# A change to a kernel

A Trainium2 kernel in raw Bass. Each change is traced through the code before it is run; then its result is given, and at the end why.

## The inputs

From the reference program:

~~~python
D_MODEL = 1024
BATCH = 1
SEQ = 256
DEPTH = 1
DEC_BATCH = 1
DEC_SEQ = 1024
PAST_LEN = 512
GRID_W = 64
HEAD_DIM = 64
ATTN_SCALE = HEAD_DIM ** -0.5
EPS = 1e-6
NA_HEADS = 8
NA_WIDTH = NA_HEADS * HEAD_DIM
NA_KH = 8
NA_KW = 16
NA_QCB = 16
NA_KCB = 32
NA_NCB = GRID_W // NA_QCB
WA_Q_HEADS = 8
WA_KV_HEADS = 2
WA_GROUP = WA_Q_HEADS // WA_KV_HEADS
WA_WIDTH = WA_Q_HEADS * HEAD_DIM
WA_KV_WIDTH = WA_KV_HEADS * HEAD_DIM
WINDOW = 128
WA_BLOCK = 128
ROPE_HALF = HEAD_DIM // 2
ROPE_BASE = 10000.0
IN_SPLITS = (NA_WIDTH, NA_WIDTH, NA_WIDTH, NA_WIDTH,
             WA_WIDTH, WA_KV_WIDTH, WA_KV_WIDTH, WA_WIDTH,
             D_MODEL, D_MODEL)
D_IN = 4 * NA_WIDTH + 2 * WA_WIDTH + 2 * WA_KV_WIDTH + 2 * D_MODEL
kernel_name = "hybrid_natten_swa_diffusion_step"
_drawn_inputs = setup_inputs
def setup_inputs(seed: int = 0) -> dict:
    key = jax.random.key(seed)
    ks = jax.random.split(key, 20)
    f32 = jnp.float32
    nrm = lambda k, shp, s: jax.random.normal(k, shp, f32) * s
    return {
        "x_prompt": nrm(ks[0], (BATCH, SEQ, D_MODEL), 1.0),
        "x_sample": nrm(ks[1], (DEC_BATCH, DEC_SEQ, D_MODEL), 1.0),
        "cache_a_k": nrm(ks[2], (DEC_BATCH, DEPTH, PAST_LEN, NA_HEADS, HEAD_DIM), 1.0),
        "cache_a_v": nrm(ks[3], (DEC_BATCH, DEPTH, PAST_LEN, NA_HEADS, HEAD_DIM), 1.0),
        "cache_b_k": nrm(ks[4], (DEC_BATCH, DEPTH, PAST_LEN, WA_KV_HEADS, HEAD_DIM), 1.0),
        "cache_b_v": nrm(ks[5], (DEC_BATCH, DEPTH, PAST_LEN, WA_KV_HEADS, HEAD_DIM), 1.0),
        "c": nrm(ks[6], (DEC_BATCH, D_MODEL), 1.0),
        "c_ctx": nrm(ks[7], (D_MODEL,), 1.0),
        "w_ada": nrm(ks[8], (DEPTH, D_MODEL, 3 * D_MODEL), D_MODEL ** -0.5),
        "b_ada": nrm(ks[9], (DEPTH, 3 * D_MODEL), 0.02),
        "w_in": nrm(ks[10], (DEPTH, D_MODEL, D_IN), D_MODEL ** -0.5),
        "rpb_a": nrm(ks[11], (DEPTH, NA_HEADS, 2 * NA_KH - 1, 2 * NA_KW - 1), 0.1),
        "sink_b": nrm(ks[12], (DEPTH, WA_Q_HEADS), 0.5),
        "w_br_a": nrm(ks[13], (DEPTH, NA_WIDTH, D_MODEL), NA_WIDTH ** -0.5),
        "w_br_b": nrm(ks[14], (DEPTH, WA_WIDTH, D_MODEL), WA_WIDTH ** -0.5),
        "w_out": nrm(ks[15], (DEPTH, D_MODEL, D_MODEL), D_MODEL ** -0.5),
        "final_norm_g": 1.0 + nrm(ks[16], (D_MODEL,), 0.02),
    }
def setup_inputs(seed=0):
    import zlib
    import numpy as np
    out = dict(_drawn_inputs(seed))
    spreads = {}
    factors = {'cache_a_k': 3.364,
     'cache_a_v': 3.015,
     'cache_b_k': 3.808,
     'cache_b_v': 3.406,
     'rpb_a': 64.0,
     'sink_b': 28.856,
     'final_norm_g': 8.197}
    for name, (base, spread) in spreads.items():
        noise = np.random.default_rng([zlib.crc32(name.encode()), seed]).standard_normal(out[name].shape)
        drawn = base * np.exp(spread * noise) if base else spread * noise
        out[name] = __import__('jax').numpy.asarray(drawn.astype(out[name].dtype))
    for name, factor in factors.items():
        out[name] = (out[name] * factor).astype(out[name].dtype)
    return out
~~~

## The kernel

This version passes the check below. Parts that the changes do not touch are left out, as marked.

~~~python
from contextlib import ExitStack
import numpy as np
import concourse.bass as bass
from concourse import mybir
F32 = mybir.dt.float32
F32R = mybir.dt.float32r
F16 = mybir.dt.float16
UP = 32768.0
HALF_UP = 16384.0
SUM_DOWN = 2.0 ** -24
SQUARE_DOWN = 2.0 ** -16
LEAST = 1e-13
# ... lines 13 to 15 left out
P = 128
D = 1024
KD = D // P
LAT, PROMPT = 1024, 256
TOK = LAT + PROMPT
# ... lines 21 to 23 left out
ROWS = LAT // GRID_W
NA_HEADS, NA_KH, NA_KW = 8, 8, 16
# ... lines 26 to 33 left out
PAIRS = 4
# ... lines 35 to 45 left out
UNITS = [UNITS9] * (PAIRS - 1) + [UNITS10] * (PAIRS + 1)
UNIT0 = [sum(len(u) for u in UNITS[:p]) for p in range(2 * PAIRS + 1)]
ENDS = [[max(i for i, u in enumerate(units) if u[0] == b) + 1 for b in range(3)] for units in UNITS]
STEPS = 9
# ... lines 50 to 63 left out
def split_mm(eng, out, lhs, rhs, n_k, first=0, last=None):
    for k in range(first, n_k if last is None else last):
        for i, (a, b) in enumerate(((0, 0), (0, 1), (1, 0))):
            mm = eng.matmul(out, lhs(a, k), rhs(b, k), start=(k == 0 and i == 0), stop=(k == n_k - 1 and i == 2))
    return mm
def front(nc, io, block, left, right, right_later, ident, scol, hm, hm_raw, wv, wkb, wt, wraw, craw, w_in, w_hi, w_lo, most):
    def sem(name):
        return nc.alloc_semaphore(name=name)
# ... lines 72 to 75 left out
    cos, sin, raw, swp, rot = (right_later[n] for n in ("cos", "sin", "raw", "swp", "rot"))
# ... lines 77 to 92 left out
    HW = VH * HD // 2
# ... lines 94 to 100 left out
    COLS = 2 * P
# ... lines 102 to 264 left out
    def _(pe):
        def modulation(k):
            pe.wait_ge(slab_in[k % RING], 16 * (k // RING + 1))
            for b in range(KD):
                r = slice(32 * (b % 4), 32 * (b % 4) + 32)
                mm = pe.matmul(mod_ps[r, 0:COLS], cpad[:, b, :], slab(k)[:, b, :], start=(b < 4), stop=(b >= 4))
            mm.then_inc(mod_mm, 1)
        def columns(k):
# ... lines 273 to 275 left out
            for half in range(2):
                c0 = 4 * k + 2 * half
                mm = pe.matmul(k_ps[:, c0:c0 + 2], rows[k][:, half * P:(half + 1) * P], sel, start=True, stop=True)
            mm.then_inc(mod_col, 1)
        def transposed(i):
# ... lines 281 to 284 left out
            for t in range(XG[g][1]):
                mm = pe.transpose(turned(i)[:, t * P:(t + 1) * P], x(g)[:, t, k * P:(k + 1) * P], ident[:, :])
            mm.then_inc(xt_done, 1)
        def first_values(k, tiles):
            pe.wait_ge(lo_done, k + 1)
            pe.wait_ge(wv_lo, k // 2 + 1)
            for t in tiles:
                for i, (a, b) in enumerate(((0, 0), (0, 1), (1, 0))):
                    mm = pe.matmul(v_ps[:, t, 0:HW], hm[:, a, k, t * P:(t + 1) * P], wv[:, b, k, 0:HW],
# ... lines 294 to 296 left out
        def keys_chunk(g, k):
# ... lines 298 to 302 left out
            for i, (a, b) in enumerate(((0, 0), (0, 1), (1, 0))):
                mm = pe.matmul(k_ps[:, 0:n], wkb[:, a, k * P:(k + 1) * P], hm[:, b, k, t0:t0 + n],
# ... lines 305 to 307 left out
        def value_unit(u):
# ... lines 309 to 311 left out
            for m, (k0, nk) in enumerate(VK):
                if u == FIRST_TILES:
                    pe.wait_ge(wv_lo, KD // 2 + m + 1)
                mm = split_mm(pe, v_ps[:, u % 4, 0:HW], lambda a, k: hm[:, a, k, t * P:(t + 1) * P],
                              lambda b, k: wv[:, b, k, n * HW:(n + 1) * HW], KD, k0, k0 + nk)
            mm.then_inc(mm_done, 1)
        def gate_sum():
            pe.wait_ge(const_set, 7)
            pe.wait_ge(h_done, len(CHUNK))
            for c in range(2):
                for s in range(2):
                    if c == 0:
                        pe.wait_ge(g_lo, s + 1)
                    for part, g in enumerate((gacc_hi[:, s, :], gacc_lo[:, s, :])):
                        mm = pe.matmul(t_ps[0:2, c, :], pick_r[:, 2 * s:2 * s + 2], g[:, c * 512:(c + 1) * 512],
# ... lines 327 to 628 left out
def pairs(nc, io, block, hm, ident, wt, wraw, craw, w_in, w_hi, w_lo, tiles, own, counts, earlier_stage, branch, earlier_sums=None, f=None):
    A = branch == "a"
    def sem(name):
        return nc.alloc_semaphore(name=f"{name}_{branch}")
    q1, q2, kk, kc, ost, otmp = (tiles[n] for n in ("q1", "q2", "kk", "kc", "ost", "otmp"))
# ... lines 634 to 647 left out
    ph, pl, xh, xl = (tiles[n] for n in ("ph", "pl", "xh", "xl"))
# ... lines 649 to 654 left out
    else:
        band, raw, swp, cos, sin = (own[n] for n in ("band", "raw", "swp", "cos", "sin"))
# ... lines 657 to 688 left out
     pv_done, ot_done, o_done, d_done, g_done, proj_done, xa, xd, m1_done, den_done) = (counts[n] for n in COUNTS)
    g_out = [counts["g_out0"], counts["g_out1"]]
    xh_in, xl_in = [counts["xh_in0"], counts["xh_in1"]], [counts["xl_in0"], counts["xl_in1"]]
    v_in, o_out, x_used = sem("v_in"), sem("o_out"), sem("x_used")
# ... lines 693 to 757 left out
    def weighted(pe, p, s):
# ... lines 759 to 783 left out
        for i, (v, probs, c0, nb) in enumerate(work):
            for part in range(2):
                mm = pe.matmul(o_ps[:, n % 2, c0 * P:(c0 + nb) * P], v.rearrange("p a c -> p (a c)"), probs(part),
# ... lines 787 to 789 left out
        if not A and (p, s) == MAXIMA_AT:
            pe.wait_ge(scale, SCALED + 3)
            mm = pe.transpose(f_ps[0:3, 0:P], mx3[:, 0:3], ident[:, :])
        if not A and (p, s) == SPREAD_AT:
            pe.wait_ge(scale, SCALED + 5)
            mm = pe.matmul(f_ps[:, 0:3], ones[0:3, :], mx3[0:3, 4:7], start=True, stop=True)
        mm.then_inc(pv_done, 1)
    def low_half(act, p, s):
        pb = p + base
        act.wait_ge(pv_done, pb * STEPS + s + 1)
        act.wait_ge(o_done, pb * STEPS + s)
        cols = 4 * P if s == 0 else 2 * P
# ... lines 802 to 805 left out
    def add_halves(dve, p, s):
        pb = p + base
        dve.wait_ge(ot_done, pb * STEPS + s + 1)
        bank = o_ps[:, (pb * STEPS + s) % 2, :]
        if s == 0:
            if not A:
                dve.wait_ge(o_out_a, PAIRS * 16)
            dve.wait_ge(o_out, p * (O_STORES * 16))
        if s == 0:
            for h in range(2):
                c = slice(2 * h * P, 2 * (h + 1) * P)
                last = dve.tensor_tensor(ost[HD * h:HD * h + HD, LAT:TOK], bank[0:HD, c], otmp[0:HD, c], ALU.add)
            last.then_inc(o_done, 1)
        elif A:
            h, j = (s - 1) // 4, (s - 1) % 4
            dst = grid(ost[HD * h:HD * h + HD, :], 0, ROWS, 2 * CW * j, 2 * CW).rearrange("p r (t c) -> p t r c", t=2)
            dve.tensor_tensor(dst, bank[0:HD, 0:2 * P].rearrange("p (t r c) -> p t r c", t=2, c=CW),
                              otmp[0:HD, 0:2 * P].rearrange("p (t r c) -> p t r c", t=2, c=CW), ALU.add
                              ).then_inc(o_done, 1)
        else:
            for t in range(2):
                last = dve.tensor_tensor(ost[HD * t:HD * t + HD, (s - 1) * P:s * P],
                                         bank[0:HD, t * P:(t + 1) * P], otmp[0:HD, t * P:(t + 1) * P], ALU.add)
            last.then_inc(o_done, 1)
# ... lines 830 to 972 left out
    def _(pe):
        def body(p, last):
            pb = p + base
            def project(n, p=p, k0=0, k1=KD):
# ... lines 977 to 985 left out
                mm = split_mm(pe, s_ps[:, bank, 0:tn], lambda a, k: tile(i, a, k),
# ... lines 987 to 989 left out
            def unit(u):
# ... lines 991 to 996 left out
                mm = split_mm(pe, d_ps[:, (UNIT0[pb] + u) % 2, 0:n], lambda a, k: tile(i, a, k), lambda b, k: hm[:, b, k, t0:t0 + n], KD)
                mm.then_inc(d_done, 1)
            def score(s, t, out, rhs, head=None):
# ... lines 1000 to 1005 left out
                cols = lambda ap: ap[..., q0:q0 + P]
                pe.matmul(out, cols(q1[:, h, :]), rhs(h, slice(0, P)), start=True, stop=False)
                return pe.matmul(out, cols(q2[:, h, :]), rhs(h, slice(0, P)), start=False, stop=True)
            def scores(s):
# ... lines 1010 to 1025 left out
                if s > 0 and not A:
# ... lines 1027 to 1032 left out
                    for out, keys, t in work:
                        r = slice(HD * t, HD * t + HD)
                        mm = pe.matmul(out, q2[r, t, q0], keys[r], start=False, stop=True)
                    mm.then_inc(s_done, 1)
                    return
                for t in range(2):
                    if s == 0:
                        for head in range(2):
                            mm = score(s, t, prompt_scores(t, head), lambda h, r: kk[r, h, LAT:TOK], head)
# ... lines 1042 to 1044 left out
                    mm = score(s, t, near_bank(s, t), lambda h, r: kk[r, h, near])
# ... lines 1046 to 1080 left out
    def _(act):
# ... lines 1082 to 1086 left out
        def body(p, last):
# ... lines 1088 to 1102 left out
            def projected(n, p=p):
# ... lines 1104 to 1107 left out
                if A and n < 3:
# ... lines 1109 to 1111 left out
                    act.activation(by_column(q1[0:HD, 1, :], g), rows(bank[HD:P, :], g), ACT.Copy, scale=sign).then_inc(xa, 1)
                elif A:
                    act.activation(by_column(kk[0:HD, 0, :], g), rows(bank[0:HD, :], g), ACT.Copy).then_inc(xa, 1)
                else:
# ... lines 1116 to 1119 left out
                    act.activation((rot if g == 2 else raw)[:, 0:tn], bank, ACT.Copy, scale=QSCALE).then_inc(r_raw, 1)
# ... lines 1121 to 1129 left out
            def exps(s):
                for t in range(2):
# ... lines 1132 to 1135 left out
                    if s == 0:
                        for h in range(2):
# ... lines 1138 to 1140 left out
                            if h == 1:
                                ex.then_inc(exp_done, 1)
# ... lines 1143 to 1148 left out
                    act.activation(probs_run(s, t, pb * STEPS + s), scores_run(s, t), ACT.Exp, bias=mx[:, t:t + 1], scale=-1.0,
                                   accum_out=den[:, t:t + 1]).then_inc(exp_done, 1)
# ... lines 1151 to 1168 left out
            def gate_out(u):
                b, t0, n = UNITS[pb][u]
                slot = GATE_SLOT[UNIT0[pb] + u]
                act.wait_ge(g_done, UNIT0[pb] + u + 1)
                act.dma_start(io["gates_d"][pb * GPP + b, :, t0:t0 + n], gst[:, slot, 0:n]).then_inc(g_out[slot], 16)
            def gate(u):
# ... lines 1175 to 1177 left out
                act.wait_ge(d_done, before + 1)
# ... lines 1179 to 1181 left out
                act.activation(gst[:, slot, 0:n], d_ps[:, before % 2, 0:n], ACT.Tanh, scale=0.5
                               ).then_inc(tanh_done if is_silu(pb, u) else g_done, 1)
# ... lines 1184 to 1190 left out
            def silu_square(u):
# ... lines 1192 to 1197 left out
                act.wait_ge(g_done, before + 1)
                act.activation(junk[:, 0:n], gst[:, GATE_SLOT[before], 0:n], ACT.Square, scale=SQUARE_DOWN,
                               accum_out=vmax[:, at:at + 1]).then_inc(sq_sum, 1)
            def tile_high(n):
                i = SPLITS[n][0]
                act.wait_ge(w_in, (p * TILES + BEFORE + n + 1) * 16)
                if A:
                    sem, value = [(proj_done, p * NG + 3), (proj_done, p * NG + 6), (d_done, UNIT0[pb] + ENDS[pb][0]),
                                  (d_done, UNIT0[pb] + ENDS[pb][1]), (d_done, UNIT0[pb] + ENDS[pb][2])][n]
                else:
                    sem, value = [(d_done, UNIT0[pb]), (d_done, UNIT0[pb] + ENDS[pb][0]), (proj_done, proj0 + p * NG + 3),
                                  (d_done, UNIT0[pb] + ENDS[pb][1 if last else 2])][n]
                act.wait_ge(sem, value)
                if last and n >= 2:
                    act.wait_ge(scale, SCALED + FACTORS)
                    act.activation(f["wb"][n - 2][:, 0, :], wraw[:, :], ACT.Copy, scale=f["fac"][:, OF_BRANCH]).then_inc(w_hi, 1)
# ... lines 1214 to 1240 left out
            for s in range(STEPS):
                if s >= 2 + BEHIND:
                    low_half(act, p, s - 2 - BEHIND)
                if not A and p == 0 and s == ROOT_AT:
                    act.wait_ge(scale, SCALED + 2)
                    act.activation(mx3[:, 0:3], mx3[:, 0:3], ACT.Sqrt).then_inc(scale, 1)
# ... lines 1247 to 1252 stand in the diff
                if s == 0 and UNITS_AHEAD:
                    gate(0)
                    gate_out(0)
                gate(s + UNITS_AHEAD)
# ... lines 1257 to 1268 left out
            if last:
# ... lines 1270 to 1276 left out
            if not A:
                act.wait_ge(o_done, pb * STEPS + STEPS - 1)
                act.dma_start(io["o_d"][pb, :, 0:LAT - P], ost[:, 0:LAT - P]).then_inc(o_out, 16)
            low_half(act, p, STEPS - 1)
            act.wait_ge(o_done, (pb + 1) * STEPS)
            t0 = 0 if A else LAT - P
            act.dma_start(io["o_d"][pb, :, t0:TOK], ost[:, t0:TOK]).then_inc(o_out, 16)
        turns(act, body)
    @block.vector
    def _(dve):
# ... lines 1287 to 1293 left out
        def body(p, last):
# ... lines 1295 to 1297 left out
            def split_keys():
                for h in range(2):
                    r0, r1 = HD * h, HD * (1 - h)
                    dve.wait_ge(ckh, loads(p) * 2 + h + 1)
                    dve.scalar_tensor_tensor(out=kc[r1:r1 + HD, h, :], in0=craw[r0:r0 + HD, 0:PAST],
                                             scalar=QSCALE if A else 1.0, in1=kc[r0:r0 + HD, h, :].bitcast(F32),
                                             op0=ALU.mult, op1=ALU.subtract).then_inc(c_split, 1)
# ... lines 1305 to 1327 left out
            def projected(n, p=p):
# ... lines 1329 to 1344 left out
                elif A and n < 3:
# ... lines 1346 to 1353 left out
                    dve.tensor_tensor(by_column(q2[HD:P, 1, :], g), rows(bank[HD:P, :], g),
                                      by_column(q1[HD:P, 1, :], g).bitcast(F32),
                                      ALU.subtract).then_inc(x_used, 1)
                elif A:
# ... lines 1358 to 1363 left out
                    for h in range(2):
                        r = slice(h * HD, (h + 1) * HD)
                        last = dve.tensor_tensor(by_column(kk[(1 - h) * HD:(2 - h) * HD, h, :], g), rows(bank[r, :], g),
                                                 by_column(kk[r, h, :], g).bitcast(F32), ALU.subtract)
                    last.then_inc(x_used, 1)
                else:
                    dve.wait_ge(r_raw, p * 3 + n + 1)
                    if g < 2:
                        dve.wait_ge(const_in, 48)
                        dve.wait_ge(x_used, p * NG + n)
                        dve.tensor_tensor(rot[:, :], raw[:, :], cos[:, tok], ALU.mult).then_inc(r_cos, 1)
                        dve.stream_shuffle(swp[:, :], raw[:, :], SWAP16).then_inc(r_swp, 1)
# ... lines 1376 to 1385 left out
                    for h in range(2):
                        r = slice(h * HD, (h + 1) * HD)
                        last = dve.tensor_tensor(q2[r, h, tok], rot[r, 0:tn], q1[r, h, tok].bitcast(F32), ALU.subtract)
# ... lines 1389 to 1446 left out
            def lower(s, pair=(0, 1)):
                n = pb * STEPS + s
                for t in pair:
# ... lines 1450 to 1461 left out
                    cols = slice(0, blocks_of(s, t) * P)
# ... lines 1463 to 1480 left out
            def all_factors():
                fac, mul3 = f["fac"], tiles["mul3"]
# ... lines 1483 to 1498 left out
                    dve.scalar_tensor_tensor(out=f["wb"][n - 2][:, 1, :], in0=wraw[:, :], scalar=f["fac"][:, OF_BRANCH],
                                             in1=f["wb"][n - 2][:, 0, :], op0=ALU.mult, op1=ALU.subtract).then_inc(w_lo, 1)
# ... lines 1501 to 1580 left out
CT = 256
PIECES = 4
OF_BRANCH, OF_OUT, OF_SUMS, OF_RESULT, OF_MERGED = (slice(i, i + 1) for i in range(5))
# ... lines 1584 to 1596 left out
def tile_high_f(act, f, m):
    act.wait_ge(f["w_in"][(m - 2) % 4], ((m - 2) // 4 + 1) * 16)
    if m == KD - 1:
        act.wait_ge(f["w_lo"], 2)
    act.activation(weight(f, m, 0), weight_raw(f, m), ACT.Copy, scale=f["fac"][:, OF_BRANCH if m < KD else OF_OUT]
                   ).then_inc(f["w_hi"], 1)
def tile_low_f(dve, f, m):
    dve.wait_ge(f["w_hi"], m - 1)
    dve.scalar_tensor_tensor(out=weight(f, m, 1), in0=weight_raw(f, m), scalar=f["fac"][:, OF_BRANCH if m < KD else OF_OUT],
                             in1=weight(f, m, 0), op0=ALU.mult, op1=ALU.subtract).then_inc(f["w_lo"], 1)
# ... lines 1607 to 1627 left out
    dve.scalar_tensor_tensor(out=oz0[:, n, 1, :, :], in0=oz0[:, n, 1, :, :], scalar=f["fac"][:, OF_SUMS],
                             in1=oz0[:, n, 0, :, :], op0=ALU.mult, op1=ALU.mult).then_inc(f["og_prod"], 1)
    dve.wait_ge(f["og_prod"], n + 1)
    dve.tensor_copy(og[:, n, 0, :, :], oz0[:, n, 1, :, :]).then_inc(f["og_hi"], 1)
def first_low(pool, f, n):
    oz0, og = f["oz0"], f["og"]
    pool.wait_ge(f["og_hi"], n + 1)
    pool.tensor_tensor(og[:, n, 1, :, :], oz0[:, n, 1, :, :], og[:, n, 0, :, :], ALU.subtract
                       ).then_inc(f["og_lo"], 1)
def finish_tables(nc, own):
    def sem(name):
        return nc.alloc_semaphore(name=f"{name}_f")
    f = dict(own)
    f["w_in"] = [sem(f"w_in{s}") for s in range(4)]
    f["first_in"] = [sem(f"first_in{n}") for n in range(PIECES)]
# ... lines 1643 to 1646 left out
def finish(nc, io, block, f, counts, w_lo, o_out_a, ko_out, o_out, x_used, sums):
    def sem(name):
        return nc.alloc_semaphore(name=f"{name}_f")
    og, oz, gt, tp, mg, x, y, gain = (f[n] for n in ("og", "oz", "gt", "tp", "mg", "x", "y", "gain"))
    ss, rms, rstd, epsc, fac = (f[n] for n in ("ss", "rms", "rstd", "epsc", "fac"))
# ... lines 1652 to 1658 stand in the diff
    x_in, y_out = [sem("x_in0"), sem("x_in1")], [sem("y_out0"), sem("y_out1")]
    gate_in, gain_in, eps_set = sem("gate_in"), sem("gain_in"), sem("eps_set")
    y_mm, gated, res, sq_done, rms_done, r_done, y_done = (
        sem(n) for n in ("y_mm", "gated", "res", "sq", "rms", "r", "y"))
    t_sum, t_gain, t_out = sem("t_sum"), sem("t_gain"), sem("t_out")
    ALL = 2 * PAIRS
    N = TOK // CT
# ... lines 1666 to 1675 stand in the diff
    tail_sum = rms[:, 0:1]
    tail_junk = oz[2].rearrange("p a b c -> p (a b c)")
    def part(i):
        return og[:, :, 2 * (i % 2):2 * (i % 2) + 2, :, :]
    def stream(i):
        return 0 if i < SAMPLE_CHUNKS else 1
    def gate(i):
        return (f["gate"], f["raw"][0])[stream(i)]
# ... lines 1684 to 1691 left out
    def _(sp):
        def load_w(m):
            if m >= 6:
                sp.wait_ge(w_in[(m - 2) % 4], (m - 2) // 4 * 16)
            load_weight(sp, f, io, m)
        def load_oz(i, n):
            if i > 1:
                sp.wait_ge(og_lo, (i - 1) * PIECES + n + 1)
            elif n >= LATE_GATES - GSLOTS:
                sp.wait_ge(first_in[n], oz_landed(0, n))
            for which, d in enumerate(("o_d", "gates_d")):
                sp.dma_start(oz[n][:, which, :, :], io[d][2 * n:2 * n + 2, :, i * CT:(i + 1) * CT].rearrange("b p t -> p b t")
                             ).then_inc(first_in[n], 16)
# ... lines 1705 to 1713 left out
        def load_x(i, e):
# ... lines 1715 to 1718 left out
            sp.dma_start(x[:, e, :], io["x"][i * CT + e * P:i * CT + (e + 1) * P, :]).then_inc(x_in[e], 16)
        def load_stream(i):
            sp.dma_start(gate(i)[:, :], io["gate_d"][stream(i):stream(i) + 1, :].to_broadcast([P, D])).then_inc(gate_in, 16)
        def store_y(i, e):
            dst = io["y"][i * CT + e * P:i * CT + (e + 1) * P, :]
# ... lines 1724 to 1728 left out
        sp.wait_ge(s_done, ALL * STEPS)
        load_gt(sp, f, io, 0, 3)
        load_w(5)
        load_gt(sp, f, io, 0, 4)
        sp.wait_ge(w_lo, TILES_TOTAL)
        load_w(6)
        load_gt(sp, f, io, 0, 5)
        for slot in range(2):
            sp.wait_ge(g_out[slot], in_slot(slot, UNIT0[ALL]) * 16)
        load_w(7)
# ... lines 1739 to 1758 stand in the diff
        load_gate(1, 5)
        for m in LATE_LOWS:
# ... lines 1761 to 1766 stand in the diff
        load_x(0, 1)
        load_stream(0)
        load_oz(2, 2)
        load_oz(2, 3)
        sp.dma_start(gain[:, :], io["gain"].to_broadcast([P, D])).then_inc(gain_in, 16)
        for i in range(N):
            if i + 2 < N:
# ... lines 1774 to 1778 left out
                for n in range(PIECES if i + 3 < N else 0):
                    load_oz(i + 3, n)
# ... lines 1781 to 1797 left out
    def _(act):
        def root(i, e):
            act.wait_ge(res, i * 4 + 2 * e + 2)
            act.activation(x[:, e, :], y[:, e, :], ACT.Square, accum_out=ss[:, e:e + 1]).then_inc(sq_done, 1)
# ... lines 1802 to 1816 stand in the diff
                if q > 0:
                    act.wait_ge(sq_done, i * 2 + q + 1)
                act.activation(tail_junk[:, 0:cols.stop - cols.start], y[:, 1, cols], ACT.Square, accum_out=tail_ss[q]
                               ).then_inc(sq_done, 1)
            act.wait_ge(t_sum, 3)
            act.wait_ge(sq_done, i * 2 + 4)
            act.activation(rms[:, 1:2], tail_ss[2], ACT.Sqrt, bias=tail_sum, scale=1.0 / D).then_inc(rms_done, 1)
            act.wait_ge(t_gain, 3)
            act.wait_ge(r_done, i * 2 + 2)
            act.activation(y[:, 1, 512:], x[:, 1, 512:], ACT.Copy, scale=rstd[:, 1:2]).then_inc(t_out, 1)
            act.wait_ge(t_out, 1)
            act.dma_start(io["y"][i * CT + P:i * CT + 2 * P, 512:], y[:, 1, 512:]).then_inc(y_out[1], 16)
        act.wait_ge(d_done, UNIT0[ALL])
# ... lines 1830 to 1842 stand in the diff
            if i == LAST:
                tail_root(i)
                continue
            root(i, 1)
            if i + 2 < N:
                merged(i + 2)
    @block.gpsimd
    def _(pool):
        def og_low(i, n):
            pool.wait_ge(og_hi, i * PIECES + n + 1)
            pool.tensor_tensor(part(i)[:, n, 1, :, :], oz[n][:, 0, :, :], part(i)[:, n, 0, :, :], ALU.subtract).then_inc(og_lo, 1)
        def branch_sums(i):
            for j in range(KD):
                pool.wait_ge(b_prod, (i * KD + j) * 2 + 2)
                pool.tensor_tensor(tp[j % 2][:, 0, :], tp[j % 2][:, 0, :], tp[j % 2][:, 1, :], ALU.add).then_inc(summed, 1)
                if i == 0 and j in GATED_UNDER:
                    og_low(1, GATED_UNDER[j])
        pool.memset(epsc[:, 0:1], EPS).then_inc(eps_set, 1)
        for n in range(PIECES):
            first_low(pool, f, n)
        branch_sums(0)
        for n in range(len(GATED_UNDER), PIECES):
            og_low(1, n)
        branch_sums(1)
        for i in range(2, N):
            for n in range(PIECES):
# ... lines 1869 to 1871 left out
    def _(pe):
        def branch(i, j, br):
            if i == 0 and br == 0:
                if j < 2:
                    pe.wait_ge(w_lo, TILES_TOTAL - 1 + j)
                wait_split(pe, f, j)
            if j == 0:
# ... lines 1879 to 1885 stand in the diff
            for j in range(first, KD):
                for br in range(2):
                    branch(i, j, br)
        def output(i, e, n, k, cols=None, out=None):
            cols = cols or slice(n * 512, (n + 1) * 512)
            for q, (a, b) in enumerate(((0, 0), (0, 1), (1, 0))):
                mm = pe.matmul(out or y_ps[:, e, cols], mg[a][:, i % 2, k, e * P:(e + 1) * P], wo[k][:, b, cols],
# ... lines 1893 to 1915 stand in the diff
                    pe.wait_ge(mg_lo, k + 1)
                    wait_split(pe, f, KD + k)
                for n in range(2):
                    output(0, e, n, k)
        branches(2, 0)
        for i in range(1, N):
            for e in range(2):
                for n in range(2):
# ... lines 1924 to 1930 left out
                    for k in range(KD):
                        if e == 0 and n == 0:
                            pe.wait_ge(mg_lo, i * KD + k + 1)
# ... lines 1934 to 1937 left out
    def _(dve):
        def gate_o(i, n):
            dve.wait_ge(first_in[n], oz_landed(i, n))
            dve.scalar_tensor_tensor(out=oz[n][:, 0, :, :], in0=oz[n][:, 0, :, :], scalar=fac[:, OF_SUMS],
                                     in1=oz[n][:, 1, :, :], op0=ALU.mult, op1=ALU.mult).then_inc(og_prod, 1)
            dve.wait_ge(og_prod, i * PIECES + n + 1)
            if i == 1:
                dve.wait_ge(og_lo, n + 1)
            else:
                for br in range(2):
                    dve.wait_ge(b_done[br], (i - 1) * KD)
            dve.tensor_copy(part(i)[:, n, 0, :, :], oz[n][:, 0, :, :]).then_inc(og_hi, 1)
# ... lines 1950 to 1969 left out
        def tail(i):
            dve.wait_ge(x_in[1], (i + 1) * 16)
            dve.wait_ge(y_out[1], i * 16)
            for q, cols in enumerate(TAIL):
                dve.wait_ge(y_mm, i * 4 + 2 + q + 1)
                dve.scalar_tensor_tensor(out=y[:, 1, cols], in0=tail_ps[q], scalar=fac[:, OF_RESULT], in1=gate(i)[:, cols],
                                         op0=ALU.mult, op1=ALU.mult).then_inc(gated, 1)
                dve.wait_ge(gated, i * 4 + 2 + q + 1)
                dve.tensor_tensor(y[:, 1, cols], y[:, 1, cols], x[:, 1, cols], ALU.add).then_inc(res, 1)
                dve.wait_ge(res, i * 4 + 2 + q + 1)
                dve.tensor_tensor(x[:, 1, cols], y[:, 1, cols], gain[:, cols], ALU.mult).then_inc(t_gain, 1)
                if q == 1:
# ... lines 1982 to 1984 left out
                    dve.tensor_scalar(tail_sum, tail_sum, 1.0 / D, None, ALU.mult).then_inc(t_sum, 1)
                    dve.wait_ge(t_sum, 2)
                    dve.tensor_scalar(tail_sum, tail_sum, EPS, None, ALU.add).then_inc(t_sum, 1)
            dve.wait_ge(rms_done, i * 2 + 2)
            dve.reciprocal(rstd[:, 1:2], rms[:, 1:2]).then_inc(r_done, 1)
            dve.wait_ge(r_done, i * 2 + 2)
            dve.wait_ge(t_gain, 3)
            dve.tensor_scalar(y[:, 1, 0:512], x[:, 1, 0:512], rstd[:, 1:2], None, ALU.mult).then_inc(y_done, 1)
        def merged_low(i, j):
            dve.wait_ge(mg_hi, i * KD + j + 1)
            dve.scalar_tensor_tensor(out=mg[1][:, i % 2, j, :], in0=tp[j % 2][:, 0, :], scalar=fac[:, OF_MERGED],
                                     in1=mg[0][:, i % 2, j, :], op0=ALU.mult, op1=ALU.subtract).then_inc(mg_lo, 1)
        def products(i, j):
            if i == 0 and j >= EARLY_GATES:
                g = f["gt_first"][:, j - EARLY_GATES, :, :]
            else:
                g = gt[(j + 2) % GSLOTS]
            if i == 0 and j >= LATE_GATES:
                dve.wait_ge(first_in[j % GSLOTS], oz_landed(0, j % GSLOTS))
            else:
                dve.wait_ge(gt_in[j % GSLOTS], gt_landed(i, j))
            if i * KD + j >= 2:
# ... lines 2007 to 2033 stand in the diff
                merged_low(1, j - 1)
            if j in LOWS[1]:
                tile_low_f(dve, f, LOWS[1][j])
        merged_low(1, KD - 1)
        for m in LATE_LOWS:
            tile_low_f(dve, f, m)
        for i in range(N):
            if i + 2 < N:
                for n in range(PIECES):
                    gate_o(i + 2, n)
# ... lines 2044 to 2046 left out
                for j in range(KD):
                    products(i + 2, j)
                    if j > 0:
                        merged_low(i + 2, j - 1)
# ... lines 2051 to 2064 left out
COUNTS = ("craw_in", "c_split", "ckh", "cvh", "s_done", "m_done", "exp_done", "r_done", "ph_done", "pl_done",
# ... lines 2066 to 2070 left out
def build(nc, io):
    w_in, w_hi, w_lo = (nc.alloc_semaphore(name=n) for n in ("w_in", "w_hi", "w_lo"))
    def sb(stack, name, shape, dt=F32, side="left"):
        return stack.enter_context(nc.sbuf_tensor(name, shape, dt, side=side))
    def ps(stack, name, shape):
        return stack.enter_context(nc.psum_tensor(name, shape, F32))
    with ExitStack() as ctx:
# ... lines 2078 to 2113 left out
        tiles = {n: sb(ctx, n, shape, dt) for n, shape, dt in (
            ("q1", [P, 2, TOK], F32R), ("q2", [P, 2, TOK], F32R), ("kk", [P, 2, TOK], F32R), ("kc", [P, 2, PAST], F32R),
            ("ost", [P, TOK], F32), ("otmp", [P, 4 * P], F32), ("mn", [P, 4], F32),
# ... lines 2117 to 2119 left out
            ("pr", [P, 2, NT * P], F32), ("rot_b", [P, 512], F32), ("spare_p", [P, 256], F32), ("xh", [P, 2, 2, NT, P], F16), ("xl", [P, 2, 2, NT, P], F16))}
        tiles.update(turn, **most)
        psum = ExitStack()
        for n, shape in (("s_ps", [P, 4, 512]), ("o_ps", [P, 2, 512]), ("d_ps", [P, 2, 512])):
            tiles[n] = ps(psum, f"{n}_pairs", shape)
        psum.close()
        with ExitStack() as region:
            own_a = {n: sb(region, n + "_a", shape, dt) for n, shape, dt in (
                ("vraw", [P, BLOCKS + 2, 2 * HD], F32), ("v16", [P, 2 * BLOCKS + 4, 2, HD], F16),
                ("vc16", [P, 8, 2, HD], F16), ("gap", [P, 512], F32), ("comb", [P, 2, NB + 2 * EDGE], F32))}
        tiles["half"] = own_a["gap"]
        with ExitStack() as region:
            own_b = {n: sb(region, n + "_b", shape, dt) for n, shape, dt in (
                ("vraw", [P, BLOCKS + 2, HD], F32), ("v16", [P, BLOCKS + 2, 2, HD], F16),
                ("vc16", [P, 4, 2, HD], F16), ("band", [P, NB], F32), ("pad", [P, 128], F32), ("gap", [P, 2048], F32), ("raw", [P, 512], F32), ("swp", [P, 512], F32),
# ... lines 2135 to 2145 stand in the diff
        for k in range(4):
            output_block(k)
# ... lines 2148 to 2155 stand in the diff
        output_block(5)
        with ExitStack() as early:
            sb(early, "kept_q", [P, 1024])
            own_f["gt_first"] = sb(early, "gt_first", [P, KD - EARLY_GATES, 2, CT])
        for k in range(6, KD):
            output_block(k)
        own_f.update({n: sb(ctx, n + "_f", shape) for n, shape in (
            ("x", [P, 2, D]), ("gate", [P, D]), ("gain", [P, D]), ("kept", [P, GAP2]))})
        own_f["mg"], own_f["tp"] = [], []
# ... lines 2165 to 2179 stand in the diff
    own_f.update({n: tiles["norm_f"][:, 2 * i:2 * i + 2] for i, n in enumerate(("ss", "rms", "rstd", "epsc"))})
    counts = {n: nc.alloc_semaphore(name=n + "_pairs") for n in COUNTS + ("g_out0", "g_out1", "sink_in", "kk_in0", "kk_in1", "xh_in0", "xh_in1", "xl_in0", "xl_in1", "pre_in", "sq_sum")}
    f = finish_tables(nc, own_f)
    with nc.Block() as block:
        stored, taken = front(nc, io, block, left, right, later, ident, small["scol"], hm, hm_raw, wv, wkb, wt, wraw, craw,
                              w_in, w_hi, w_lo, most)
        o_out_a, ko_out, sums_a = pairs(nc, io, block, hm, ident, wt, wraw, craw, w_in, w_hi, w_lo, tiles, own_a, counts,
                                (stored, taken), "a")
        o_out, x_used, sums_b = pairs(nc, io, block, hm, ident, wt, wraw, craw, w_in, w_hi, w_lo, tiles, own_b, counts,
                              (o_out_a, ko_out), "b", sums_a, f)
        finish(nc, io, block, f, counts, w_lo, o_out_a, ko_out, o_out, x_used, sums_b)
def constants():
# ... lines 2192 to 2196 left out
    t = np.arange(LAT)
# ... lines 2198 to 2203 left out
def neighbourhood():
    r, q = np.arange(P)[:, None] // CW, np.arange(P)[:, None] % CW
    kr, kc = np.arange(P)[None] // CW, np.arange(P)[None] % CW
    first = np.clip(r - NA_KH // 2, 0, ROWS - NA_KH)
# ... lines 2208 to 2216 left out
def layout(x_prompt, x_sample, cache_a_k, cache_a_v, cache_b_k, cache_b_v, c, c_ctx, w_ada, b_ada, w_in, rpb_a,
# ... lines 2218 to 2232 left out
    cols = f(w_in)[0].reshape(KD, P, -1).transpose(1, 0, 2)
# ... lines 2234 to 2260 left out
    io = {}
# ... lines 2262 to 2264 left out
        io[name] = nc.dram_tensor(name, shape, F32, kind="Internal").ap()
    for name, shape in OUTS.items():
        io[name] = nc.dram_tensor(name, shape, F32, kind="ExternalOutput").ap()
# ... lines 2268 to 2274 left out
~~~

## The check

Each version is built for the chip and then run in the instruction-level simulator with its race detector on. The run must end, and the outputs must be finite and agree with the reference within bounds. A version can fail by a data race, a semaphore race, a deadlock, NaN or inf, wrong values, a read of memory that it has not written, or a refusal by the build. The simulator fills memory that was never written with NaN and refuses most reads of bytes that still belong to an earlier tile.

## Change 1, to the kernel above

~~~diff
--- before.py
+++ after.py
@@ -1247,6 +1247,10 @@
                 if last and s == 6:
                     act.wait_ge(o_done, pb * STEPS + 3)
                     act.dma_start(io["o_d"][pb, :, 0:2 * P], ost[:, 0:2 * P]).then_inc(o_out, 16)
+                if last and s == 8:
+                    act.wait_ge(o_done, pb * STEPS + 5)
+                    act.wait_ge(o_out, p * 32 + 16)
+                    act.dma_start(io["o_d"][pb, :, 2 * P:4 * P], ost[:, 2 * P:4 * P]).then_inc(o_out, 16)
                 if s > 0:
                     exps(s)
                 upper(s)
@@ -1652,7 +1656,8 @@
     b_ps, y_ps, wb, wo = f["b_ps"], f["y_ps"], f["wb"], f["wo"]
     w_in, first_in, gt_in = f["w_in"], f["first_in"], f["gt_in"]
     og_prod, og_hi, og_lo = f["og_prod"], f["og_hi"], f["og_lo"]
-    s_done, exp_done, o_done, g_done, d_done = (counts[n] for n in ("s_done", "exp_done", "o_done", "g_done", "d_done"))
+    s_done, exp_done, o_done, g_done, d_done, pv_done = (
+        counts[n] for n in ("s_done", "exp_done", "o_done", "g_done", "d_done", "pv_done"))
     g_out = [counts["g_out0"], counts["g_out1"]]
     b_prod, summed, mg_hi, mg_lo = (sem(n) for n in ("b_prod", "summed", "mg_hi", "mg_lo"))
     b_done = [sem("b_done0"), sem("b_done1")]
@@ -1666,10 +1671,10 @@
     LAST = N - 1
     SAMPLE_CHUNKS = LAT // CT
     weighted, low_half, add_halves, ost = sums
-    HIGHS = {0: {2: 5, 3: 6, 4: 7, 5: 8, 6: 9, 7: 10}, 1: {0: 11, 1: 12, 2: 13, 3: 14, 4: 15}}
-    LOWS = {0: {2: 5, 3: 6, 4: 7}, 1: {0: 8, 1: 9, 2: 10, 3: 11, 4: 12, 5: 13}}
+    HIGHS = {0: {5: 8, 6: 9, 7: 10}, 1: {0: 11, 1: 12, 2: 13, 3: 14, 4: 15}}
+    LOWS = {1: {0: 8, 1: 9, 2: 10, 3: 11, 4: 12, 5: 13}}
     LATE_LOWS = (14, 15)
-    GATED_UNDER = {4: 0, 5: 1}
+    GATED_UNDER = {4: 0, 5: 1, 6: 2, 7: 3}
     TAIL = [slice(0, 512), slice(512, 768), slice(768, 1024)]
     tail_ss = [ss[:, 0:1], ss[:, 1:2], epsc[:, 1:2]]
     tail_ps = [y_ps[:, 1, 0:512], y_ps[:, 1, 512:768], y_ps[:, 0, 0:256]]
@@ -1739,20 +1744,19 @@
         load_gt(sp, f, io, 0, 6)
         load_gt(sp, f, io, 0, 7)
         sp.wait_ge(d_done, UNIT0[ALL])
-        load_oz(1, 0)
-        load_oz(1, 1)
+        sp.wait_ge(o_out, PAIRS * 32)
+        for n in range(PIECES):
+            load_oz(1, n)
         wait_split(sp, f, 3)
         load_w(8)
         load_gate(1, 0)
         load_gate(1, 1)
         load_w(9)
         load_w(10)
-        sp.wait_ge(o_out, PAIRS * 32 + 16)
-        load_oz(1, 2)
-        load_oz(1, 3)
+        load_w(11)
+        sp.wait_ge(pv_done, ALL * STEPS)
         load_gate(1, 2)
         load_gate(1, 3)
-        load_w(11)
         load_w(12)
         load_w(13)
         load_gate(1, 4)
@@ -1761,6 +1765,7 @@
             load_w(m)
         load_gate(1, 6)
         load_gate(1, 7)
+        sp.wait_ge(o_out, PAIRS * 32 + 16)
         load_oz(2, 0)
         load_oz(2, 1)
         load_x(0, 0)
@@ -1802,15 +1807,14 @@
             act.wait_ge(sq_done, i * 2 + e + 1)
             act.activation(rms[:, e:e + 1], ss[:, e:e + 1], ACT.Sqrt, bias=epsc[:, 0:1], scale=1.0 / D
                            ).then_inc(rms_done, 1)
-        def merged(i):
-            for j in range(KD):
+        def merged_high(i, j):
+            act.wait_ge(summed, i * KD + j + 1)
+            act.activation(mg[0][:, i % 2, j, :], tp[j % 2][:, 0, :], ACT.Copy, scale=fac[:, OF_MERGED]).then_inc(mg_hi, 1)
+        def merged(i, first=0):
+            for j in range(first, KD):
                 if j in HIGHS.get(i, {}):
                     tile_high_f(act, f, HIGHS[i][j])
-                act.wait_ge(summed, i * KD + j + 1)
-                act.activation(mg[0][:, i % 2, j, :], tp[j % 2][:, 0, :], ACT.Copy, scale=fac[:, OF_MERGED]).then_inc(mg_hi, 1)
-                if i == 0 and j == 0:
-                    act.wait_ge(o_done, ALL * STEPS)
-                    act.dma_start(io["o_d"][ALL - 1, :, LAT - P:TOK], ost[:, LAT - P:TOK]).then_inc(o_out, 16)
+                merged_high(i, j)
         def tail_root(i):
             for q, cols in enumerate(TAIL):
                 act.wait_ge(res, i * 4 + 2 + q + 1)
@@ -1830,13 +1834,21 @@
         tile_high_f(act, f, 2)
         low_half(act, PAIRS - 1, STEPS - 3)
         tile_high_f(act, f, 3)
+        tile_high_f(act, f, 4)
+        merged_high(0, 0)
+        tile_high_f(act, f, 5)
         low_half(act, PAIRS - 1, STEPS - 2)
-        act.wait_ge(o_done, ALL * STEPS - 1)
-        act.dma_start(io["o_d"][ALL - 1, :, 2 * P:LAT - P], ost[:, 2 * P:LAT - P]).then_inc(o_out, 16)
-        tile_high_f(act, f, 4)
+        merged_high(0, 1)
+        tile_high_f(act, f, 6)
+        merged_high(0, 2)
+        tile_high_f(act, f, 7)
+        merged_high(0, 3)
         low_half(act, PAIRS - 1, STEPS - 1)
+        act.wait_ge(o_done, ALL * STEPS)
+        act.wait_ge(o_out, PAIRS * 32)
+        act.dma_start(io["o_d"][ALL - 1, :, 4 * P:TOK], ost[:, 4 * P:TOK]).then_inc(o_out, 16)
         act.wait_ge(eps_set, 1)
-        merged(0)
+        merged(0, 4)
         merged(1)
         for i in range(N):
             root(i, 0)
@@ -1879,7 +1891,7 @@
                 pe.wait_ge(og_lo, i * PIECES + 2 * br + 2)
             if i * KD + j >= 2:
                 pe.wait_ge(b_prod, 2 * (i * KD + j - 2) + br + 1)
-            split_mm(pe, b_ps[:, j % 2, br, 0:CT],
+            split_mm(pe, b_ps[j % 2][:, br, 0:CT],
                      lambda a, k: wb[j][:, a, (4 * br + k) * P:(4 * br + k + 1) * P],
                      lambda b, k: part(i)[:, 2 * br + k // 2, b, k % 2, :], 4).then_inc(b_done[br], 1)
         def branches(i, first):
@@ -1893,23 +1905,24 @@
                                start=(k == 0 and q == 0), stop=(k == KD - 1 and q == 2))
             if k == KD - 1:
                 mm.then_inc(y_mm, 1)
+        pe.wait_ge(g_done, UNIT0[ALL])
+        branch(0, 0, 0)
+        branch(0, 0, 1)
         pe.wait_ge(exp_done, ALL * 2 * STEPS)
-        branch(0, 0, 0)
         branch(0, 1, 0)
-        branch(0, 0, 1)
+        branch(0, 1, 1)
         weighted(pe, PAIRS - 1, STEPS - 2)
-        branch(0, 1, 1)
-        branch(0, 2, 0)
-        branch(0, 2, 1)
+        for j in range(2, 5):
+            branch(0, j, 0)
+            branch(0, j, 1)
         weighted(pe, PAIRS - 1, STEPS - 1)
-        branches(0, 3)
+        branches(0, 5)
         branch(1, 0, 0)
         branch(1, 1, 0)
         branch(1, 0, 1)
         branch(1, 1, 1)
         branches(1, 2)
         pe.wait_ge(o_done, ALL * STEPS)
-        pe.wait_ge(g_done, UNIT0[ALL])
         for e in range(2):
             for k in range(KD):
                 if e == 0:
@@ -2007,27 +2020,32 @@
                 dve.wait_ge(mg_lo, i * KD + j - 1)
             for br in range(2):
                 dve.wait_ge(b_done[br], i * KD + j + 1)
-                dve.scalar_tensor_tensor(out=tp[j % 2][:, br, :], in0=g[:, br, :], scalar=1.0, in1=b_ps[:, j % 2, br, 0:CT],
+                dve.scalar_tensor_tensor(out=tp[j % 2][:, br, :], in0=g[:, br, :], scalar=1.0, in1=b_ps[j % 2][:, br, 0:CT],
                                          op0=ALU.add, op1=ALU.mult).then_inc(b_prod, 1)
         add_halves(dve, PAIRS - 1, STEPS - 3)
         tile_low_f(dve, f, 2)
         products(0, 0)
         tile_low_f(dve, f, 3)
-        add_halves(dve, PAIRS - 1, STEPS - 2)
         products(0, 1)
         tile_low_f(dve, f, 4)
+        merged_low(0, 0)
+        tile_low_f(dve, f, 5)
+        add_halves(dve, PAIRS - 1, STEPS - 2)
+        products(0, 2)
+        merged_low(0, 1)
+        tile_low_f(dve, f, 6)
+        products(0, 3)
+        merged_low(0, 2)
+        tile_low_f(dve, f, 7)
+        products(0, 4)
+        merged_low(0, 3)
+        gate_o(1, GATED_UNDER[4])
         add_halves(dve, PAIRS - 1, STEPS - 1)
-        merged_low(0, 0)
-        for j in range(2, KD):
+        for j in range(5, KD):
             products(0, j)
             merged_low(0, j - 1)
-            if j in LOWS[0]:
-                tile_low_f(dve, f, LOWS[0][j])
-            if j in GATED_UNDER:
-                gate_o(1, GATED_UNDER[j])
+            gate_o(1, GATED_UNDER[j])
         merged_low(0, KD - 1)
-        for n in range(len(GATED_UNDER), PIECES):
-            gate_o(1, n)
         for j in range(KD):
             products(1, j)
             if j > 0:
@@ -2135,11 +2153,14 @@
                 ("cos", [P, LAT], F32), ("sin", [P, LAT], F32))}
     with ExitStack() as ctx:
         sb(ctx, "turned", [P, BOTTOM])
-        wb = [sb(ctx, f"wb{j}", [P, 4, D], F16) for j in range(2, KD - 1)]
+        wb, oz = [], []
+        for j in range(2, KD - 1):
+            wb.append(sb(ctx, f"wb{j}", [P, 2, D], F16))
+            oz.append(sb(ctx, f"oz{j - 2}", [P, 2, 2, CT])[:, :, :, :])
         with ExitStack() as early:
             unused = sb(early, "unused", [P, KD, TOK])
         wb.append(sb(ctx, f"wb{KD - 1}", [P, 4, D], F16))
-        wo, raw, oz = [], [], []
+        wo, raw = [], []
         def output_block(k):
             wo.append(sb(ctx, f"wo{k}", [P, 2, D], F16))
             raw.append(sb(ctx, f"wo_raw{k}", [P, D]))
@@ -2148,8 +2169,7 @@
         sb(ctx, "kept", [P, P])
         first = []
         for j in range(2):
-            first.append(sb(ctx, f"wb{j}", [P, 2, D], F16))
-            oz.append(sb(ctx, f"oz{j}", [P, 2, 2, CT])[:, :, :, :])
+            first.append(sb(ctx, f"wb{j}", [P, 4, D], F16))
         wb = first + wb
         output_block(4)
         own_f = {"y": sb(ctx, "y_f", [P, 2, D])}
@@ -2165,15 +2185,15 @@
         for n in range(2):
             own_f["mg"].append(sb(ctx, f"mg{n}", [P, 2, KD, CT], F16))
             own_f["tp"].append(sb(ctx, f"tp{n}", [P, 2, CT]))
-        for n in range(2, PIECES):
-            oz.append(sb(ctx, f"oz{n}", [P, 2, 2, CT])[:, :, :, :])
+        sb(ctx, "kept_oz", [P, 2, 2, 2, CT])
         gt = [sb(ctx, f"gt{n}", [P, 2, CT]) for n in range(GSLOTS)]
         own_f["gt"] = [gt[1], gt[0], gt[2], gt[3]]
         with ExitStack() as early:
             own_f["oz0"] = sb(early, "oz_first", [P, PIECES, 2, 2, CT])
         own_f["og"] = sb(ctx, "og", [P, PIECES, 4, 2, CT], F16)
-        own_f["b_ps"] = ps(ctx, "b_ps", [P, 2, 2, 512])
+        odd = ps(ctx, "b_odd", [P, 2, 512])
         own_f["y_ps"] = ps(ctx, "y_ps", [P, 2, D])
+        own_f["b_ps"] = [ps(ctx, "b_even", [P, 2, 512]), odd]
         x = own_f["x"]
         own_f.update(wb=wb, wo=wo, raw=raw, oz=oz, stage=[wraw[:, :], craw[:, :], x[:, 0, :], x[:, 1, :]], unused=unused)
         own_f["fac"] = most["fac"]
~~~

### Trace

1. The hunks in order.
- ACT, last pair of branch b: a new store of `ost[:, 2 * P:4 * P]` at s == 8.
- `pv_done` is unpacked in `finish`. `HIGHS[0]` loses j = 2..4, `LOWS[0]` goes, `GATED_UNDER` gains 6 and 7.
- SP: all of `load_oz(1, n)` comes early after `o_out` 128. `load_w(11)` moves up, `pv_done` guards `load_gate(1, 2)`, and `o_out` 144 moves before `load_oz(2, 0)`.
- ACT: `merged_high` is split out. Chunk 0, j = 0..3, is interleaved with `low_half`. The final store is 4P:TOK.
- PE: `branch(0, 0..1, *)` precedes `weighted(STEPS - 2)`; j = 2..4 precede `weighted(STEPS - 1)`. `g_done` is waited first.
- DVE: `products(0, 1)` and `merged_low(0, 0)` precede `add_halves(STEPS - 2)`; `products(0, 2..4)` and `merged_low(0, 1..3)` precede `add_halves(STEPS - 1)`.
- SBUF: `wb2..6` shrink to [P,2,D], each followed by an `oz`. `wb0/1` become [P,4,D], and `kept_oz` fills the old hole. PSUM: `b_ps` becomes `b_odd`, then `y_ps`, then `b_even`.

2. Stores. Earlier pairs give 3·32 = 96 and s == 6 gives 112. The new store waits 3·32 + 16 = 112 and gives 128; the last waits 128 and gives 144. Columns 2P:4P come from `add_halves` s = 3, 4, so `pb * STEPS + 5` is the right count. Columns 0:2P, 2P:4P and 4P:TOK cover everything. SP's 128 and 144 match, with each increment ordered behind the previous one. Closed.

3. PSUM. `b_odd` is banks 0-1, `y_ps` 2-5, `b_even` 6-7. In the pairs phase `s_ps` is 0-3, `o_ps` 4-5 and `d_ps` 6-7. j = 0 uses 6-7 after `pe.wait_ge(g_done, UNIT0[ALL])`, when the gates have been read out. j = 1 uses 0-1 after `exp_done`. `y_ps` waits `o_done` ALL·STEPS before the first `output`. All 8 banks are used with no clash. `b_ps[j % 2][:, br, 0:CT]` is one 1 KiB run in one bank. Closed.

4. Deadlock.
- ACT `merged_high(0, 0)` needs `summed` 1, hence `products(0, 0)`, hence PE `branch(0, 0, *)`, which needs nothing later on ACT.
- DVE `tile_low_f(5)` needs `w_hi` 4, given after `merged_high(0, 0)`.
- `add_halves(7)` needs `low_half(7)`, behind `tile_high_f(5)` and PE's `weighted(7)`.
- `products(0, 4)` waits `mg_lo` 3, given by `merged_low(0, 2)`.
- `low_half(8)` follows `merged_high(0, 3)` and needs `weighted(8)` after `branch(0, 4, 1)`, which needs `b_prod` of j = 2.
- `merged_low(0, 4)` needs `merged(0, 4)`, which follows `o_done` ALL·STEPS, set by `add_halves(8)` earlier on DVE.
No cycle among the printed lines.

5. `wb`/`oz`. Five pairs of 4096 + 4096 B equal the old five 8192 B, so later addresses hold. `oz` gets five entries; four are used. The printed matmuls and splits index only halves 0 and 1 of `wb`. `load_oz(1, *)` waits `d_done` ALL, the count ACT also awaits before writing `wb2`. `hm`'s own declaration is left out. Closed as far as printed.

6. Which pairs tiles lie under `gt`, `tp` and `mg`? The later allocations ascend `mg0` 8192 B, `tp0` 2048, `mg1` 8192, `tp1` 2048, old `oz2/3` (now `kept_oz`) 8192, `gt0..3` 2048 each. The pairs tiles ascend `pr`, `rot_b` 2048, `spare_p` 1024, `xh`, `xl`, then branch b's `vraw`, `v16`, `vc16`, `band`, `pad` 512, `gap` 8192. NT and NB are left out. Branch b scores three near blocks plus four past blocks, so NT = 7 and NB = 384 are inferred: `pr`, `xh` and `xl` are 7168 B each. With BLOCKS = 8 (also inferred), `vraw` and `v16` are 2560 B each, `vc16` is 1024 and `band` 1536.

7. The absolute anchor is not printed, so it is fitted. Place `gt2` at `gap`. Then `gt1` is `band` + `pad` = 2048 B, and `gt0` is `vc16` plus the last 1024 B of `v16`. That explains the new `sp.wait_ge(pv_done, ALL * STEPS)` before `load_gate(1, 2)` and `load_gate(1, 3)`, because `weighted` reads `v16` and `vc16`. Below, old `oz2/3` cover 8192 B: the first 1536 B of `v16`, `vraw` 2560, and the top 4096 of `xl`. Hence the old `o_out` 144 wait before loading them. Next down, `tp1` covers `xl` bytes 1024..3071, `mg1` covers all of `xh` and the first 1024 B of `xl`, and `tp0` covers `spare_p` and half of `rot_b`. `mg0` covers the rest of `rot_b` and `pr`, exactly 8192 B. The fit leaves no remainder.

8. The old order agrees with the fit. `products(0, 0)` wrote `tp0` early, over scratch. `products(0, 1)` wrote `tp1` only after `add_halves(7)`, so `weighted(7)` was over. `merged_low(0, 0)` wrote `mg1` only after `add_halves(8)`, when every read of `xh` was over.

9. Does anything replace that order? PE now issues `branch(0, 1, 0)`, `branch(0, 1, 1)`, then `weighted(pe, PAIRS - 1, STEPS - 2)`. DVE `products(0, 1)` waits `dve.wait_ge(b_done[br], i * KD + j + 1)`, that is 2, given before `weighted(7)`. It then writes `tp[1]` while `weighted(7)` reads its transposed probabilities from `xh`/`xl`. No printed DVE wait names `pv_done` or `ot_done` until `add_halves(7)`, now later.

10. The same holds for `merged_low(0, 0)`. It waits `mg_hi` 1, and `merged_high(0, 0)` waits only `summed` 1. It writes `mg[1][:, 0, 0, :]`, the first 512 B of `mg1`, over `xh`. `merged_low(0, 1..3)` also precede `add_halves(8)`. Could double buffering save it? `xh` and `xl` hold two slots, but steps 7 and 8 are both unread at that point, so either slot is live.

11. `mg0` over `pr` looks milder: `pr` feeds the high and low halves before the transposes, and DVE's share of that work is earlier on its queue. The other consumer is left out.

12. Remaining: `og_low` under j = 4..7 pairs with `gate_o(1, 0..3)` on DVE, and `og_prod`/`og_hi` counts keep piece order. `load_w(11)` waits `w_in[1]` ≥ 32, given by m = 3 and 7; its buffer's previous owner is left out, though the raw buffers of 8..10 already load at that stage.

13. Weighing. Semaphores, PSUM banks and progress close. The first fault met is the DVE write of `tp1` and `mg1` over `xl`/`xh` while PE's last two `weighted` calls still read them, unordered on every schedule if the fitted layout is right. Since the anchor and NT are inferred, some doubt stays. The forecast is a data race reported by the detector, ahead of any wrong value.

Verdict before the run: it fails with a data race (chance of passing: 30 in 100).

### Result

The version read memory that it had not written, or went out of bounds.

~~~text
RuntimeError: Attempt to read data for sbuf tensor xl (id: 77) accessed memory that's potentially conflicting with
  - tp1 (line 2092, 
~~~

## Trying a fix

Step 9 found this fault. The message, cut after `(line 2092,`, names `xl`, read by PE, and `tp1`, written by DVE's `products(0, 1)` before `weighted(pe, PAIRS - 1, STEPS - 2)` ends. A DVE `pv_done` wait there also orders the `mg1` writes of step 10.

~~~diff
--- before.py
+++ after.py
@@ -2027,4 +2027,5 @@
         products(0, 0)
         tile_low_f(dve, f, 3)
+        dve.wait_ge(pv_done, ALL * STEPS - 1)
         products(0, 1)
         tile_low_f(dve, f, 4)
~~~

`pv_done` 71 closes step 7's reads. PE reaches it after `branch(0, 1, 1)`, before needing `b_prod` of j = 0, so no cycle forms. Step number 71 likely uses slot 1, bytes 3584 up, while `tp1` ends at 3071 of `xl` and `merged_low(0, 0..3)` covers 2048 B of `xh`. The old order also wrote `tp1` before `weighted(8)`. The slot order and anchor remain inferred, and another overlap may have been hidden. Chance of passing: 73 in 100.

The patched version passed the check.

The pass confirms that ordering `products(0, 1)` behind `weighted` for STEPS - 2 cures the fault; it was not run on a chip. The lines in which `weighted` picks its operands are left out, so that this call is the reader of `xl` is inferred from the message and the pass. No run tests the `mg1` overlap or slot order alone, and both rest on left-out lines. Lost is the overlap of that `weighted` with `products(0, 1)` and with the DVE work queued behind it; issuing this `weighted` before `branch(0, 1, 0)` would also order it. "The old order also wrote `tp1` before `weighted(8)`" is false: no printed wait orders the two.

## Why change 1 failed

The rule is the checker's: it refuses most reads of bytes of an earlier tile once a later tile has taken them. Before the change, `add_halves` for STEPS - 2 stood first and waited `ot_done`, behind `low_half` and its `pv_done` wait, so the reads had finished.

A chip would be harmed when DVE's write lands first: the Trainium skill's architecture page calls unsynchronised access by two engines to one memory a real hazard. Not run on a chip.

The trace in hindsight. The trace reached the cause; step 13 chose the wrong report. It let the race detector speak "ahead of any wrong value" and never weighed the stated refusal of reads of bytes held by another tile, which step 9's own pair meets directly.

Step 10 is also too broad in "either slot is live" for all four `merged_low` calls. If the first axis after the partitions of `xl` and `xh` is the slot, which no printed line decides, STEPS - 2 is index 7·9 + 7 = 70, slot 0, and the last step is 71, slot 1. `merged_low(0, 0)` to `(0, 3)` would write bytes 0 to 2047 of `xh`, slot 0. Calls 1 to 3 follow `add_halves` for STEPS - 2, so only call 0 precedes that protection. The patched version's wait stands ahead of call 0 too, and its pass agrees with this layout without proving it.

Step 8 likewise skipped that, before the change, `products(0, 1)` was unordered with the last `weighted`; slot 0 would explain why that passed. Step 13 repeats the slip with "last two `weighted` calls": on that layout only the call for STEPS - 2 is exposed.

To carry over. When a write is moved ahead of a wait in a kernel whose later tiles reuse earlier addresses, find which old tile lies beneath and whether its last read is still ordered before the write. If the old tile is read afterwards, weigh the checker's ownership refusal beside its race report.
